# A change to a kernel

A Trainium2 kernel in raw Bass. Each change is traced through the code before it is run; then its result is given, and at the end why.

## The inputs

From the reference program:

~~~python
D_MODEL = 1024
BATCH = 1
SEQ = 256
DEPTH = 2
N_MIXERS = 2
SB_HEADS = 16
SB_HEAD_DIM = D_MODEL // SB_HEADS
SB_BLOCK = 128
RET_HEADS = 4
RET_QK_DIM = D_MODEL // RET_HEADS
RET_V_DIM = 2 * D_MODEL // RET_HEADS
RET_CHUNK = 128
ROPE_BASE = 10000.0
MLP_HIDDEN = 4 * D_MODEL
RMS_EPS = 1e-6
GN_EPS = 1e-6
N_SB_LAYERS = (DEPTH + N_MIXERS - 1) // N_MIXERS
N_RET_LAYERS = DEPTH // N_MIXERS
F32 = jnp.float32
DEPTH_2 = 1
N_META = 16
BLOCK = 128
PAD = BLOCK - N_META
EPS = 1e-6
NEG_INF = -1e30
H_A = 8
DK_A = 128
DV_A = 128
CONV_K = 4
CHUNK = 64
H_B = 8
DH_B = 128
FORGET_BIAS = 2.0
N_KEYS = 128
N_EXPERTS = N_KEYS * N_KEYS
H_P = 8
D_QP = 256
TOPK = 16
PEER_BLOCK = 256
A_QK = H_A * DK_A
A_V = H_A * DV_A
B_W = H_B * DH_B
BRANCH_W = A_V
CONV_CH = 2 * A_QK + A_V
IN_SIZES = (CONV_CH, A_V, H_A, H_A, 3 * B_W, H_B, 2 * D_MODEL)
IN_COLS = 2 * A_QK + 2 * A_V + 2 * H_A + 3 * B_W + H_B + 2 * D_MODEL
_drawn_inputs = setup_inputs
def setup_inputs(seed=0):
    out = dict(first_inputs(seed))
    for name, value in second_inputs(seed + 1).items():
        if name != "x":
            out[name + "_2"] = value
    return out
def setup_inputs(seed=0):
    import zlib
    import numpy as np
    out = dict(_drawn_inputs(seed))
    spreads = {}
    factors = {'norm_mix_2': 4.606,
     'o_norm_a_2': 8.0,
     'q_norm_b_2': 8.0,
     'k_norm_b_2': 8.0,
     'f_bias_2': 4.861,
     'norm_ffn_2': 8.0,
     'peer_wq_2': 4.04,
     'peer_sub_keys_2': 3.98,
     'expert_u_2': 4.446,
     'expert_v_2': 4.003}
    for name, (base, spread) in spreads.items():
        noise = np.random.default_rng([zlib.crc32(name.encode()), seed]).standard_normal(out[name].shape)
        drawn = base * np.exp(spread * noise) if base else spread * noise
        out[name] = jnp.asarray(drawn.astype(out[name].dtype))
    for name, factor in factors.items():
        out[name] = (out[name] * factor).astype(out[name].dtype)
    return out
~~~

## The kernel

This version passes the check below. Parts that the changes do not touch are left out, as marked.

~~~python
from contextlib import ExitStack
import numpy as np
import concourse.bass as bass
from concourse import mybir
F32 = mybir.dt.float32
F32R = mybir.dt.float32r
I32 = mybir.dt.int32
U32 = mybir.dt.uint32
ALU = mybir.AluOpType
ACT = mybir.ActivationFunctionType
AX = mybir.AxisListType.X
P = 128
D = 1024
KD = D // P
S = 256
NT = S // P
META = 16
SM = META + S
# ... lines 19 to 22 left out
HG = 4
# ... lines 24 to 44 left out
TILES = [(0, META), (META, P), (META + P, P)]
AT_ONCE = ("ident", "ones", "from_here", "g_mix0", "g_mix1", "g_mlp0", "g_mlp1", "g_mixer", "g_peer_cols")
# ... lines 47 to 57 left out
def per_partition(v):
    return v.reshape(-1, P).T
def weight_stream(a):
    w_in = a["w_in_2"][0]
    at = np.cumsum([0, CONV_CH, D, H2, H2, CONV_CH, H2, 2 * D])
# ... lines 63 to 78 left out
    where, at = {}, 0
# ... lines 80 to 83 left out
def shape_constants():
    p, f = np.arange(P)[:, None], np.arange(P)[None, :]
    c = {}
    c["ident"] = (p == f)
    c["ones"] = np.ones((P, P))
    c["from_here"] = (p >= f)
    before = (p < f)
# ... lines 91 to 113 left out
def vectors(a):
# ... lines 115 to 124 left out
    rows = {"g_final": a["g_final"], "g_peer": a["norm_ffn_2"][0]}
    v.update({k: np.broadcast_to(x, (P, D)) for k, x in rows.items()})
# ... lines 127 to 130 left out
        self.sem, self.start, self.total = nc.alloc_semaphore(name), {}, 0
# ... lines 132 to 134 left out
    def at(self, stage, k):
        return self.start[stage] + k
class Steps:
    def __init__(self, nc, name):
        self.sem, self.n = nc.alloc_semaphore(name), 0
    def of(self, ins):
        ins.then_inc(self.sem, 1)
        self.n += 1
        return ins
# ... lines 144 to 169 left out
ROW_BUFFER, ROW_TURN, ROW_PRIOR = [], [], []
# ... lines 171 to 184 left out
class Program:
# ... lines 186 to 196 left out
    def place_constants(self, group):
        t = self.place("sb_" + group, [P, self.ins["constants_" + group].shape[1]])
        for name, (rows, at, n) in self.where[group].items():
            self.C[name] = t[0:rows, at:at + n]
        return t
    def memory(self):
        nc = self.nc
        self.top = self.most = (nc.sbuf_base + 63) // 32 * 32
        self.C = {}
        self.psum = nc.alloc_psum_tensor("banks", [P, 8 * BANK], F32)
# ... lines 207 to 283 left out
        at = self.top
        self.d_states = self.place("dS", [P, 2, HG * P])
        self.top = at
        for n in ("dAT", "dA", "dT", "dTT"):
# ... lines 288 to 300 left out
        at = self.top
# ... lines 302 to 305 left out
        at = self.top
# ... lines 307 to 346 left out
    def signals(self):
# ... lines 348 to 363 left out
        self.st, at = {}, 0
# ... lines 365 to 367 left out
        self.freed_v, self.freed_a = s("cols_banks_freed_by_vector"), s("cols_banks_freed_by_scalar")
        self.cols_done_v, self.cols_done_a = s("cols_made_by_vector"), s("cols_made_by_scalar")
        for name, n in COLS:
            if name != "branch_b":
                self.freed_a.plan(name, n // 2 if name in PUT else n)
            if name in PUT or name == "queries":
                self.freed_v.plan(name, n // 2 if name in PUT else n)
            if name in ("mlp_up0", "mlp_up1", "conv", "branch_b"):
                self.cols_done_v.plan(name, n)
            if name in ("mlp_up0", "mlp_up1"):
                self.cols_done_a.plan(name, n)
        self.tile0, self.rows_done = s("rows_tile0_summed"), s("rows_made")
        for name, halves in HALVES.items():
            self.tile0.plan(name, halves)
            self.rows_done.plan(name, halves * NT)
        self.squared_v, self.squared_a = s("squares_summed_by_vector"), s("squares_summed_by_scalar")
        self.rooted = s("roots_made")
        self.diag_v, self.diag_a = s("root_diagonals_by_vector"), s("root_diagonals_by_scalar")
        for name, n in (("sb", NT), ("ret", 1), ("mixer", NT)):
            self.diag_v.plan(name, n)
        self.diag_a.plan("ret", 1)
        self.pieces_scaled = nc.alloc_semaphore("mixer_pieces_scaled")
        self.roots_spread, self.roots_moved = s("rows_of_roots_made"), s("rows_of_roots_moved")
        for signal, other in ((self.roots_spread, "ret"), (self.roots_moved, "mixer")):
            for name in ("sb", other):
                signal.plan(name, 1)
        self.inverse_ready = nc.alloc_semaphore("inverse_squares_ready")
        self.turns_scaled = nc.alloc_semaphore("ret_turns_scaled")
        self.meta_normed = nc.alloc_semaphore("meta_normed")
        self.gained, self.gained_squared = nc.alloc_semaphore("rows_gained"), nc.alloc_semaphore("halves_squared")
        self.mixer_sums, self.final_sums = nc.alloc_semaphore("mixer_sums"), nc.alloc_semaphore("final_sums")
        self.h_normed, self.tokens_ready = nc.alloc_semaphore("h_normed"), nc.alloc_semaphore("tokens_ready")
        for name, n_v, n_a in SQUARES:
            self.squared_v.plan(name, n_v)
            self.squared_a.plan(name, n_a)
        for name, n in ROOTS:
            self.rooted.plan(name, n)
        self.turned, self.turned_hi, self.turned_lo = s("pieces_turned"), s("pieces_hi_made"), s("pieces_lo_made")
        for name, n in TURNED:
            for signal in (self.turned, self.turned_hi, self.turned_lo):
                signal.plan(name, n if name != "mixer" else 4 if signal is self.turned else 1 + n)
        self.sb_put_q, self.sb_put_k = nc.alloc_semaphore("sb_q_put"), nc.alloc_semaphore("sb_k_put")
        (self.sb_log, self.sb_kept, self.sb_capped, self.sb_out_hi) = (
            nc.alloc_semaphore("sb_" + n) for n in ("log_made", "kept", "capped", "out_hi"))
        self.attention = {n: s("attention_" + n) for n in (
            "scores", "moved", "bounded", "exp", "shifted", "differences", "sums", "weights", "values", "outputs")}
        for n, signal in self.attention.items():
            signal.plan("sb", SB_H // 2)
            if n in ("scores", "values"):
                signal.plan("ret", RET_H * (NT if n == "values" else 1))
            if n != "moved":
                signal.plan("fa", H2)
        (self.ret_rotated, self.ret_v_put, self.ret_g_put, self.ret_decayed, self.ret_var, self.ret_root, self.ret_gated) = (nc.alloc_semaphore("ret_" + n) for n in (
            "rotated", "v_put", "gates_put", "decayed", "variance", "root", "gated"))
        (self.small_hi_made, self.small_lo_made, self.small_done, self.lam_exp_b, self.lam_exp_a, self.lam_y, self.lam_soft,
         self.lam_cum, self.lam_eg, self.lam_tail, self.lam_ready, self.tok_turned, self.tok_ready) = (
            nc.alloc_semaphore(n) for n in (
                "small_hi", "small_lo", "small_rows", "lam_exp_b", "lam_exp_a", "lam_y", "lam_soft", "lam_cum", "lam_eg",
                "lam_tail", "lam_ready", "tok_turned", "tok_ready"))
        self.conv_silu = nc.alloc_semaphore("conv_silu")
        self.conv_moved = nc.alloc_semaphore("conv_padded")
        self.rms_sq, self.rms_sums, self.rms_read, self.rms_ready, self.rms_scaled = (
            s(n) for n in ("rms_squares", "rms_sums", "rms_read", "rms_roots", "rms_scaled"))
        for name, squares, n in (("conv", 8, 8), ("outs", 2, 12)):
            self.rms_sq.plan(name, squares)
            for signal in (self.rms_sums, self.rms_read, self.rms_ready, self.rms_scaled):
                signal.plan(name, n)
# ... lines 435 to 441 stand in the diff
            for n, k in names.items():
                self.d[n].plan(group, k)
        self.first_query = len(HALF_BLOCKS) // 2 + 1
        self.half_made, self.fill_moved = nc.alloc_semaphore("halves_made"), nc.alloc_semaphore("half_blocks_moved")
        self.z_gated = nc.alloc_semaphore("z_gated")
        self.fa_turned, self.fa_gain = nc.alloc_semaphore("fa_v_turned"), nc.alloc_semaphore("fa_gain")
        self.fa_v_put = nc.alloc_semaphore("fa_v_cleared_and_put")
        self.branch_hi = nc.alloc_semaphore("branch_hi_made")
        self.branch_lo = nc.alloc_semaphore("branch_lo_made")
        self.y_gated, self.merged = nc.alloc_semaphore("branches_gated"), nc.alloc_semaphore("branches_added")
        self.merged_hi = nc.alloc_semaphore("merged_hi")
        self.v_in = [nc.alloc_semaphore(f"last_v_landed{j}") for j in range(APART)]
        self.first_half = len(HALF_BLOCKS) // 2 + 2
        self.keyed, self.scored = nc.alloc_semaphore("key_products"), nc.alloc_semaphore("key_scores_moved")
        self.uv_in = [nc.alloc_semaphore(f"uv_landed{j}") for j in range(NUV)]
        (self.indexed, self.neg_top, self.gate_exp, self.dots, self.gelu, self.coefs, self.diags, self.added, self.final) = (
            nc.alloc_semaphore(n) for n in ("indices", "neg_top", "gate_exp", "dots", "gelu", "coefs", "diagonals", "rows_added",
                                            "h_final"))
    def attended(self, step, stage, n):
        return self.attention[step].sem, self.attention[step].at(stage, n)
    def bank(self, b, width=BANK):
        return self.psum[:, b * BANK:b * BANK + width]
    def banks(self, first, n, width=BANK):
        return self.psum[:, first * BANK:(first + n) * BANK].rearrange("p (b n) -> p b n", b=n)[:, :, 0:width]
    def sync_blocks(self):
        w, own = self.ins["weights"], N_BLOCKS - AHEAD
        for b in range(own):
            if b == own - 1:
                self.sp.wait_ge(self.rows_done.sem, self.rows_done.at("mix_out", 4))
                self.sync_ahead(own)
                self.sync_ahead(own + 1)
            if b >= SLOTS:
                self.sp.wait_ge(self.lo_made, PARTS * (b - SLOTS + 1))
            self.sp.dma_start(self.raw[b % SLOTS][:, :], w[b]).then_inc(self.block_full[b % SLOTS], 16)
        self.sync_ahead(own + 2)
        self.sync_ahead(own + 3)
    def sync_ahead(self, b):
        j = b - (N_BLOCKS - AHEAD)
        self.sp.dma_start(self.ahead[j][:, :], self.ins["weights"][b]).then_inc(self.ahead_full[j], 16)
    def landing(self, b):
        j = b - (N_BLOCKS - AHEAD)
        if j >= 0:
            return self.ahead[j], (self.ahead_full[j], 16)
        return self.raw[b % SLOTS], (self.block_full[b % SLOTS], 16 * (b // SLOTS + 1))
    def scalar_split(self, b):
        if b >= N_BLOCKS:
            return
        n = BLK // PARTS
        raw, landed = self.landing(b)
        self.act.wait_ge(*landed)
        if b >= SLOTS:
            self.act.wait_ge(self.blocks_read, b - SLOTS + 1)
        for p in range(PARTS):
            f = slice(p * n, (p + 1) * n)
            self.act.activation(self.w_hi[b % SLOTS][:, f], raw[:, f], ACT.Copy).then_inc(self.hi_made, 1)
    def vector_split(self, b, parts=range(PARTS)):
        if b >= N_BLOCKS:
            return
        n = BLK // PARTS
        for p in parts:
            f = slice(p * n, (p + 1) * n)
            self.dve.wait_ge(self.hi_made, PARTS * b + p + 1)
            self.dve.tensor_tensor(self.w_lo[b % SLOTS][:, f], self.landing(b)[0][:, f], self.w_hi[b % SLOTS][:, f],
                                   ALU.subtract).then_inc(self.lo_made, 1)
    def gpsimd_split(self, b, p):
        n = BLK // PARTS
        f = slice(p * n, (p + 1) * n)
# ... lines 509 to 521 left out
    def tensor_cols(self, name, x, width, turned=None, s0=0, s1=None, started=False):
# ... lines 523 to 545 left out
    def tensor_rows(self, name, n_k, x, turned=None, ready=None, between=None):
# ... lines 547 to 605 left out
    def turn_h(self, name, k, t):
        return self.pe.transpose(self.turned_bank(name, k)[:, t * P:(t + 1) * P], self.h[:, t, k * P:(k + 1) * P], self.C["ident"][:, :])
    def scalar_rows(self, name, turned=None, gain=None):
# ... lines 609 to 615 left out
    def vector_rows(self, name, n_k, evac, turned=None, gain=None):
# ... lines 617 to 645 left out
    def scalar_turned(self, name, gain, k0, k1):
        for k in range(k0, k1):
            self.act.wait_ge(self.turned.sem, self.turned.at(name, k + 1))
            self.act.activation(self.x[0][:, k, 0:S], self.turned_bank(name, k), ACT.Copy, scale=gain[:, k:k + 1]).then_inc(self.turned_hi.sem, 1)
# ... lines 650 to 660 left out
    def scalar_put(self, name, dst, width):
        st = self.st[name]
        for s in range(st.n):
            self.act.wait_ge(self.blocks_read, st.first + s + 1)
            self.scalar_split(st.first + s + SLOTS)
            if s % 2 == 1:
                self.act.activation(dst[:, 2 * s:2 * s + 2, :], self.cols_bank(name, s, width), ACT.Copy).then_inc(self.freed_a.sem, 1)
# ... lines 668 to 696 left out
    def vector_diag(self, name, roots):
        self.dve.wait_ge(self.rooted.sem, self.rooted.at(name, 1))
        self.dve.tensor_scalar(self.diag_root[0][:, :], self.C["ident"][:, :], roots[:, 0:1], None, ALU.mult).then_inc(self.diag_v.sem, 1)
    def scalar_diag(self, name, roots):
        self.act.wait_ge(self.rooted.sem, self.rooted.at(name, 2))
        self.act.activation(self.diag_root[1][:, :], self.C["ident"][:, :], ACT.Copy, scale=roots[:, 1:2]).then_inc(self.diag_a.sem, 1)
# ... lines 703 to 705 left out
    def tensor_turn(self, name, rows, pieces):
        for k in range(pieces):
            if k >= 8:
                self.pe.wait_ge(self.turned_lo.sem, self.turned_lo.at(name, k - 7))
            for ap, n, c in rows:
                tr = self.pe.transpose(self.bank(k % 8)[:, c:c + n], ap[:, k * P:(k + 1) * P], self.C["ident"][0:n, 0:n])
# ... lines 712 to 824 left out
    def scalar_stick(self):
# ... lines 826 to 835 left out
        act.activation(self.junk_a[:, 0:S], self.bank(0, S), ACT.Copy, scale=SB_D ** -0.5).then_inc(self.roots_moved.sem, 1)
        qk = self.st["sb_qk"].first
        self.scalar_split(qk + SLOTS)
        for i in range(1, 5):
            c = 2 * (i - 1)
            act.wait_ge(self.blocks_read, qk + 2 * i)
            act.activation(self.sb_qk[:, 8 + c:10 + c, :], self.bank(5).rearrange("p (two n) -> p two n", two=2),
                           ACT.Copy).then_inc(self.sb_put_k, 1)
# ... lines 844 to 863 left out
    def scalar_stick_soft(self, c):
# ... lines 865 to 871 left out
        act.activation(self.sb_z[:, c % 3, :, 0:S], z[:, :, 0:S], ACT.Copy, scale=self.rstd[:, 0:1])
        act.activation(self.sb_z[:, c % 3, :, S:384], z[:, :, S:384], ACT.Copy, scale=self.rstd[:, 1:2]).then_inc(self.attention["moved"].sem, 1)
# ... lines 874 to 880 left out
    def scalar_stick_out(self, c):
        self.act.wait_ge(*self.attended("values", "sb", c + 1))
        self.act.activation(self.sb_o[0][:, c, :], self.bank(2 * (c % 2), S), ACT.Copy).then_inc(self.sb_out_hi, 1)
    def vector_stick(self):
# ... lines 885 to 891 left out
        for t in range(NT):
            dve.tensor_scalar(self.diag_root[t][:, :], self.C["ident"][:, :], self.rstd[:, t:t + 1], None, ALU.mult).then_inc(self.diag_v.sem, 1)
# ... lines 894 to 1070 left out
    def tensor_retention_turn(self, hd):
        pe = self.pe
        pe.wait_ge(self.ret_gated, NT * (hd + 1))
        for i in range(2):
            for j in range(2):
                f = slice((4 * hd + 2 * i + j) * P, (4 * hd + 2 * i + j + 1) * P)
                for t in range(NT):
                    tr = pe.transpose(self.bank(2 + i)[:, j * S + t * P:j * S + (t + 1) * P], self.ret_g[:, t, f], self.C["ident"][:, :])
# ... lines 1079 to 1096 left out
    def scalar_retention(self):
# ... lines 1098 to 1101 left out
        for hd in range(RET_H):
            for gate, dst, func, put in ((0, self.ret_v, ACT.Copy, self.ret_v_put), (1, self.ret_g, ACT.Silu, self.ret_g_put)):
# ... lines 1104 to 1119 left out
    def scalar_retention_turned(self, hd):
        for i in range(2):
            self.act.wait_ge(self.turned.sem, self.turned.at("ret_out", 2 * hd + i + 1))
            self.act.activation(self.ret_o[0][:, 4 * hd + 2 * i:4 * hd + 2 * i + 2, :],
                                self.bank(2 + i).rearrange("p (two n) -> p two n", two=2), ACT.Copy).then_inc(self.turned_hi.sem, 1)
# ... lines 1125 to 1128 left out
        both = self.ret_qk[:, o:o + 4, :].rearrange("p (h two) n -> p h two n", two=2)
# ... lines 1130 to 1229 left out
    def vector_last_rows(self):
# ... lines 1231 to 1261 left out
        for t in range(NT):
            dve.tensor_scalar(self.diag_root[t][:, :], self.C["ident"][:, :], self.mixer_root[:, t:t + 1], None,
                              ALU.mult).then_inc(self.diag_v.sem, 1)
    def scalar_last_rows(self):
# ... lines 1266 to 1269 left out
        act.activation(self.x[0][:, :, 0:META], self.meta_scaled(), ACT.Copy).then_inc(self.turned_hi.sem, 1)
# ... lines 1271 to 1282 left out
        act.activation(self.small[0][:, :, :], self.C["small"].rearrange("p (k n) -> p k n", k=KD), ACT.Copy).then_inc(self.small_hi_made, 1)
# ... lines 1284 to 1295 left out
    def tensor_mixer_pieces(self, pieces):
        for k in pieces:
            for t in range(NT):
                tr = self.pe.transpose(self.mixer_piece(k)[:, t * P:(t + 1) * P], self.hg[:, t, k * P:(k + 1) * P], self.C["ident"][:, :])
        tr.then_inc(self.turned.sem, 1)
    def tensor_mixer_first(self):
# ... lines 1302 to 1304 left out
        for k in range(KD):
            tr = pe.transpose(self.bank(0)[:, k * META:(k + 1) * META], self.meta_rows[:, k * P:(k + 1) * P], self.C["ident"][0:META, 0:META])
# ... lines 1307 to 1322 left out
    def scalar_mixer_norm(self):
        self.act.wait_ge(self.turned.sem, self.turned.at("mixer", 4))
        self.act.activation(self.junk_a[:, 0:S], self.bank(2, S), ACT.Copy).then_inc(self.roots_moved.sem, 1)
        for k in range(KD):
            self.act.wait_ge(self.pieces_scaled, k + 2)
            self.act.activation(self.x[0][:, k, META:SM], self.piece_scaled(k), ACT.Copy).then_inc(self.turned_hi.sem, 1)
# ... lines 1329 to 1359 left out
        at = slice(quarter * QUARTER, quarter * QUARTER + H2)
# ... lines 1361 to 1389 left out
        dve, C, row, step = self.dve, self.C, self.row, self.v_step
# ... lines 1391 to 1424 left out
    def tensor_token_columns(self):
# ... lines 1426 to 1428 left out
        for t, (c, n) in enumerate(TILES):
            for j in range(4):
                o = (4 * t + j) * H2
                tr = pe.transpose(ps[0:n, o:o + H2], self.lam[0:H2, j, c:c + n], self.C["ident"][0:H2, 0:H2])
# ... lines 1433 to 1484 left out
    def scalar_conv(self):
# ... lines 1486 to 1489 left out
        for s in range(st.n):
# ... lines 1491 to 1495 left out
            act.activation(self.conv_in[:, at:at + 2, pad:], self.conv_bank(s), ACT.Copy)
            for sub in range(2):
                j = 2 * s + sub
                moved = act.activation(self.conv_out[:, j, :], self.conv_bank(s)[:, sub, :], ACT.Copy, scale=w[:, j, pad:pad + 1])
# ... lines 1500 to 1548 left out
    def of(self, name, t):
        x = self.d_meta[name][:, :] if t == 0 else self.d_wide[name][:, t - 1, :]
        return x.rearrange("p (h n) -> p h n", h=HG)
    def each(self, constant, n, at=0):
# ... lines 1553 to 1560 left out
    def joined(self, lvl, t, j):
        n = TILES[t][1]
        return self.level_bank(t, j)[:, 0:HG * n // 2].rearrange("p (h b s) -> p h b s", h=HG, s=1 << lvl)
    def whole(self, lvl, t):
        return t > 0 and lvl == self.LEVELS[t] - 1
    def level_count(self, lvl, t):
        return sum(len(self.active(l)) for l in range(1, lvl)) + self.active(lvl).index(t) + 1
# ... lines 1568 to 1590 left out
    def scalar_fill(self, i):
# ... lines 1592 to 1595 left out
        if name == "fa_qkv":
            act.activation(self.fa_qkv[:, c, :], self.bank(FILL_BANK, SM), ACT.Copy).then_inc(self.fill_moved, 1)
        elif name == "delta_z":
            act.activation(self.spent(0)[:, c // HG, c % HG, :], self.bank(FILL_BANK, S), ACT.Silu).then_inc(self.fill_moved, 1)
        else:
            act.activation(self.y[c // KD][:, c % KD, :], self.bank(FILL_BANK, S), ACT.Copy if c // KD else ACT.Sigmoid).then_inc(self.fill_moved, 1)
        if sub:
            self.scalar_split(b + SLOTS)
    def vector_fill(self, i):
        name, s, sub, b = self.fill(i)
        if i and sub == 0:
            self.vector_split(b - 1 + SLOTS)
    def fill_point(self, engine_fill, group, point):
        if (group, point) in FILL_AT:
            engine_fill(FILL_AT[group, point])
    def spent(self, group):
        return self.conv_out[:, :, :].rearrange("p (a g h) n -> p a g h n", a=3, g=2)[:, 0:2, group, :, 0:S]
    def delta_outputs(self):
        return self.conv_out[:, 2 * H2:3 * H2, 0:S]
    def tensor_delta(self, group):
        pe, C, d = self.pe, self.C, self.d
        q, k, v = self.group_qkv(group)
        def wait(name, n):
            pe.wait_ge(d[name].sem, d[name].at(group, n))
        def fill(point):
            self.fill_point(self.tensor_fill, group, point)
        if group == 0:
            pe.wait_ge(self.rows_spread, 16 * 3)
        for j, name in enumerate(("G", "beta", "eG")):
            if j:
                wait("rows_used", j)
            for hh in range(HG):
                h = group * HG + hh
                mm = self.tensor_pick(self.bank(hh, SM), name, h, hh, SM)
            mm.then_inc(d["rows"].sem, 1)
            fill(j)
        wait("rows_used", 3)
        if group == 0:
            pe.wait_ge(self.conv_silu, self.st["conv"].n)
        for t, (c, n) in enumerate(TILES):
            tile = slice(c, c + n)
            kk, qk, kt, vt = (self.bank(b)[0:n, :] for b in range(4))
            if t:
                wait("prod_used", t)
            for hh in range(HG):
                mm = pe.matmul(kk[:, hh * n:(hh + 1) * n], k[:, hh, tile], self.d_kb[:, hh, tile], start=True, stop=True)
                if t:
                    mm = pe.matmul(qk[:, hh * n:(hh + 1) * n], k[:, hh, tile], q[:, hh, tile], start=True, stop=True)
            mm.then_inc(d["prod"].sem, 1)
            if t:
                wait("turn_used", t)
            for hh in range(HG):
                pe.transpose(kt[:, hh * P:(hh + 1) * P], k[:, hh, tile], C["ident"][:, :])
                mm = pe.transpose(vt[:, hh * P:(hh + 1) * P], v[:, hh, tile], C["ident"][:, :])
            mm.then_inc(d["turn"].sem, 1)
            fill(3 + t)
            wait("masked", t + 1)
            back = self.bank(4 + t)[0:n, :]
            for hh in range(HG):
                mm = pe.transpose(back[:, hh * n:(hh + 1) * n], self.of("dAT", t)[:, hh, :], C["ident"][0:n, 0:n])
            mm.then_inc(d["back"].sem, 1)
        fill(6)
        fill(7)
        wait("A", 3)
        for lvl in range(1, 7):
            for t in self.active(lvl):
                n, i, half = TILES[t][1], self.level_count(lvl, t), P // 2
                a, b, tt = self.of("dA", t), self.of("dB", t), self.of("dTT", t)
                turned, ps = self.level_bank(t, 1), self.joined(lvl, t, 0)
                if lvl > 1:
                    wait("T", self.level_count(lvl - 1, t))
                else:
# ... lines 1668 to 1676 stand in the diff
                    if self.whole(lvl, t):
                        mm = pe.matmul(ps[0:half, hh, 0, :], a[half:P, hh, 0:half], tt[half:P, hh, half:P], start=True, stop=True)
                    else:
                        mm = pe.matmul(ps[:, hh], b[:, hh, :], self.second(tt, lvl)[:, hh], start=True, stop=True)
                mm.then_inc(d["M"].sem, 1)
            fill(6 + 2 * lvl)
            for t in self.active(lvl):
                n, i, half = TILES[t][1], self.level_count(lvl, t), P // 2
                m1, tm, pzt = self.of("dM", t), self.of("dT", t), self.joined(lvl, t, 2)
                wait("M1", i)
                for hh in range(HG):
                    if self.whole(lvl, t):
                        mm = pe.matmul(pzt[0:half, hh, 0, :], tm[0:half, hh, 0:half], m1[0:half, hh, 0:half], start=True, stop=True)
                    else:
                        mm = pe.matmul(pzt[:, hh], tm[:, hh, :], m1[:, hh, 0:n // 2].rearrange("p (b s) -> p b s", s=1 << lvl),
                                       start=True, stop=True)
                mm.then_inc(d["Z"].sem, 1)
            fill(7 + 2 * lvl)
        wait("T", 15)
        H = [slice(hh * P, (hh + 1) * P) for hh in range(HG)]
        for t, (c, n) in enumerate(TILES):
            tile, tt = slice(c, c + n), self.of("dTT", t)
            St = self.d_states[:, 1 - t % 2, :]
            right = self.d_bv[0:n, t, :]
            if t:
                ks = self.bank(0)
                wait("state", t)
                for hh in range(HG):
                    mm = pe.matmul(ks[:, H[hh]], k[:, hh, tile], St[:, H[hh]], start=True, stop=True)
                mm.then_inc(d["ks"].sem, 1)
                fill(19 + 2 * t)
                wait("rhs", t)
                right = self.d_rhs[:, :]
            pv = self.bank(1)[0:n, :]
            for hh in range(HG):
                mm = pe.matmul(pv[:, H[hh]], tt[:, hh, :], right[:, H[hh]], start=True, stop=True)
            mm.then_inc(d["pv"].sem, 1)
            fill(20 + 2 * t)
            wait("vn", t + 1)
            if t < 2:
                ps = self.bank(2)
                for hh in range(HG):
                    mm = pe.matmul(ps[:, H[hh]], self.d_ktail[0:n, t, H[hh]], self.d_vn[0:n, H[hh]], start=True, stop=True)
                mm.then_inc(d["sp"].sem, 1)
            if t:
                po, xc = self.bank(3 + t), slice(c - META, c - META + n)
                for hh in range(HG):
                    pe.matmul(po[:, H[hh]], St[:, H[hh]], self.d_qe[:, hh, xc], start=True, stop=False)
                    mm = pe.matmul(po[:, H[hh]], self.d_vn[:, H[hh]], self.d_attn[:, t - 1, H[hh]], start=False, stop=True)
                mm.then_inc(d["po"].sem, 1)
        fill(25)
    def level_bank(self, t, j):
        if t == 0:
            return self.bank(6)[0:META, 2 * HG * META * (j > 0) + HG * META * (j == 2):]
        return self.bank(3 * (t - 1) + j)
    def scalar_delta(self, group):
        act, d = self.act, self.d
        def fill(point):
            self.fill_point(self.scalar_fill, group, point)
        fill(0)
        for c, n in TILES:
            act.wait_ge(d["rows_used"].sem, d["rows_used"].at(group, 1))
            act.activation(self.d_gam[0:n, :, c:c + n], self.d_gam[0:n, :, c:c + n], ACT.Exp).then_inc(d["gam"].sem, 1)
        fill(1)
        fill(2)
        for t, (c, n) in enumerate(TILES):
            act.wait_ge(d["turn"].sem, d["turn"].at(group, t + 1))
            for hh in range(HG):
                h, f = group * HG + hh, slice(hh * P, (hh + 1) * P)
                act.activation(self.d_ktail[0:n, t, f], self.bank(2)[0:n, f], ACT.Copy, scale=self.token_scalar(t, 3, h))
                made = act.activation(self.d_bv[0:n, t, f], self.bank(3)[0:n, f], ACT.Copy, scale=self.token_scalar(t, 0, h))
            made.then_inc(d["turn_used"].sem, 1)
            fill(3 + t)
            act.wait_ge(d["back"].sem, d["back"].at(group, t + 1))
            act.activation(self.of("dA", t), self.bank(4 + t)[0:n, 0:HG * n].rearrange("p (h n) -> p h n", h=HG),
                           ACT.Copy).then_inc(d["A"].sem, 1)
        fill(6)
        fill(7)
        for lvl in range(1, 7):
# ... lines 1756 to 1766 stand in the diff
        for t, (c, n) in enumerate(TILES):
            if t:
                fill(19 + 2 * t)
            act.wait_ge(d["pv"].sem, d["pv"].at(group, t + 1))
            if t == 2:
                act.wait_ge(d["po"].sem, d["po"].at(group, 1))
            act.activation(self.d_vn[0:n, :], self.bank(1)[0:n, :], ACT.Copy).then_inc(d["vn"].sem, 1)
            fill(20 + 2 * t)
        fill(25)
    def vector_delta(self, group):
        dve, d, step = self.dve, self.d, self.v_step
        q, k, v = self.group_qkv(group)
        last = self.d_last
        def wait(name, n):
            dve.wait_ge(d[name].sem, d[name].at(group, n))
        def fill(point):
            self.fill_point(self.vector_fill, group, point)
        rows = self.banks(0, HG, SM)
        wait("rows", 1)
        for t, (c, n) in enumerate(TILES):
            for hh in range(HG):
                g = dve.tensor_scalar(self.d_gam[0:n, hh, c:c + n], self.bank(hh)[0:n, c:c + n],
                                      self.token_scalar(t, 1, group * HG + hh), 0.0, ALU.subtract, ALU.min)
                if (t, hh) != (2, HG - 1):
                    step.of(g)
        g.then_inc(d["rows_used"].sem, 1)
        if group == 0:
            for i in CONV_FILLS:
                self.vector_fill(i)
        fill(0)
        wait("rows", 2)
        dve.tensor_tensor(self.d_kb[:, :, :], k, rows, ALU.mult).then_inc(d["rows_used"].sem, 1)
        fill(1)
        wait("rows", 3)
        for t, (c, n) in enumerate(TILES):
            step.of(dve.tensor_copy(last[:, :, t:t + 1], rows[:, :, c + n - 1:c + n]))
        dve.tensor_tensor(self.d_qe[:, :, :], q[:, :, META:SM], rows[:, :, META:SM], ALU.mult).then_inc(d["rows_used"].sem, 1)
        fill(2)
        dve.wait_ge(step.sem, step.n)
        for t, (c, n) in enumerate(TILES):
            tile = slice(c, c + n)
            kk, qk = (self.bank(b)[0:n, :] for b in range(2))
            at = self.of("dAT", t)
            wait("prod", t + 1)
            wait("gam", t + 1)
            first = dve.tensor_tensor(at, kk[:, 0:HG * n].rearrange("p (h n) -> p h n", h=HG), self.d_gam[0:n, :, tile], ALU.mult)
            if t == 0:
                first.then_inc(d["prod_used"].sem, 1)
                wait("prod_used", 1)
            else:
                step.of(first)
                dve.wait_ge(step.sem, step.n)
            dve.tensor_tensor(at, at, self.each("earlier", n), ALU.mult).then_inc(d["masked"].sem, 1)
            if t:
                x = self.d_attn[:, t - 1, :].rearrange("p (h n) -> p h n", h=HG)
                dve.tensor_tensor(x, qk[:, :].rearrange("p (h n) -> p h n", h=HG), self.d_gam[0:n, :, tile],
                                  ALU.mult).then_inc(d["prod_used"].sem, 1)
                wait("prod_used", t + 1)
                dve.tensor_tensor(x, x, self.each("not_later", P), ALU.mult).then_inc(d["attn"].sem, 1)
            fill(3 + t)
            wait("masked", t + 1)
            step.of(dve.tensor_tensor(self.of("dTT", t), at, self.each("next", n), ALU.mult))
            dve.wait_ge(step.sem, step.n)
            dve.tensor_tensor(self.of("dTT", t), self.each("ident", n), self.of("dTT", t), ALU.subtract).then_inc(d["T0"].sem, 1)
        fill(6)
        fill(7)
        for lvl in range(1, 7):
            fill(6 + 2 * lvl)
            for t in self.active(lvl):
                i = self.level_count(lvl, t)
                tt, pzt = self.second(self.of("dTT", t), lvl), self.joined(lvl, t, 2)
                if self.whole(lvl, t):
                    tt, pzt = (x[0:P // 2] for x in (tt, pzt))
                wait("Z", i)
                wait(*(("T", self.level_count(lvl - 1, t)) if lvl > 1 else ("T0", t + 1)))
                dve.tensor_tensor(tt, tt, pzt, ALU.subtract).then_inc(d["T"].sem, 1)
            fill(7 + 2 * lvl)
        H = [slice(hh * P, (hh + 1) * P) for hh in range(HG)]
        for t, (c, n) in enumerate(TILES):
            St, new = self.d_states[:, 1 - t % 2, :], self.d_states[:, t % 2, :]
            if t:
                ks = self.bank(0)
                wait("ks", t)
                wait("turn_used", 3)
                for hh in range(HG):
                    x = dve.scalar_tensor_tensor(self.d_rhs[:, H[hh]], ks[:, H[hh]], self.token_scalar(t, 2, group * HG + hh),
                                                 self.d_bv[:, t, H[hh]], ALU.mult, ALU.add)
                x.then_inc(d["rhs"].sem, 1)
                fill(19 + 2 * t)
            ps = self.bank(2)
            if t == 0:
                wait("sp", 1)
                dve.tensor_copy(new, ps).then_inc(d["state"].sem, 1)
                fill(20)
                continue
            if t == 1:
                wait("sp", 2)
                wait("state", 1)
                for hh in range(HG):
                    x = dve.scalar_tensor_tensor(new[:, H[hh]], St[:, H[hh]], last[:, hh, t:t + 1], ps[:, H[hh]], ALU.mult, ALU.add)
                x.then_inc(d["state"].sem, 1)
            po, xc = self.bank(3 + t), slice(c - META, c - META + n)
            fill(20 + 2 * t)
            wait("po", t)
            dve.tensor_copy(self.delta_outputs()[:, group * HG:(group + 1) * HG, xc],
                            po[:, :].rearrange("p (h n) -> p h n", h=HG)).then_inc(d["out"].sem, 1)
        fill(25)
    def gpsimd_delta(self, group):
        pool, d, step = self.pool, self.d, self.g_step
        def wait(name, n):
            pool.wait_ge(d[name].sem, d[name].at(group, n))
        wait("prod_used", 3)
        for lvl in range(1, 7):
            for t in self.active(lvl):
                if self.whole(lvl, t):
# ... lines 1882 to 1888 stand in the diff
    OUT_FILLS = {1: 41, 3: 42, 5: 43, 7: 44, 9: 45, 10: 46, 11: 47}
    def out_squares(self, c):
        i, hd = c // 4, 2 * (c % 4)
        if i == 2:
            return self.spent(1)[:, hd // HG, hd % HG:hd % HG + 2, :], S
        return self.fa_sq[:, i, hd:hd + 2, :], SM
    def tensor_outs(self):
        pe, C = self.pe, self.C
        v = self.fa_qkv[:, 2 * H2:3 * H2, :]
        j = 0
        pe.wait_ge(self.fill_moved, 24)
        pe.wait_ge(self.d["out"].sem, self.d["out"].at(1, 2))
        for t, (c, n) in enumerate(TILES):
            for half in range(2):
                ps = self.bank(j)[0:n, :]
                for hh in range(4):
                    tr = pe.transpose(ps[:, hh * P:(hh + 1) * P], v[:, 4 * half + hh, c:c + n], C["ident"][:, :])
                tr.then_inc(self.fa_turned, 1)
                j += 1
        self.tensor_fill(BETWEEN_FILLS[0])
        pe.wait_ge(self.fa_v_put, 1 + 6)
        for c in range(12):
            pe.wait_ge(self.rms_sq.sem, self.rms_sq.at("outs", 1 if c < 4 else 2))
            if c >= 3:
                pe.wait_ge(self.rms_read.sem, self.rms_read.at("outs", c - 2))
            self.tensor_sums(self.out_squares(c)[0], c, self.out_squares(c)[1])
            if c in self.OUT_FILLS:
                self.tensor_fill(self.OUT_FILLS[c])
    def scalar_outs(self):
        act, out = self.act, self.delta_outputs()
        act.wait_ge(self.d["out"].sem, self.d["out"].at(1, 2))
        act.activation(self.spent(1), out.rearrange("p (a h) n -> p a h n", a=2), ACT.Square)
        self.scalar_fill(BETWEEN_FILLS[0])
        act.wait_ge(self.rms_sq.sem, self.rms_sq.at("outs", 1))
        act.activation(self.fa_sq[:, 1], self.fa_qkv[:, H2:2 * H2, :], ACT.Square).then_inc(self.rms_sq.sem, 1)
        act.preload_act_table_set(LN_EXP)
        for c in range(12):
            squares, width = self.out_squares(c)
            self.scalar_roots("outs", squares, c, width, 1.0 / DH)
            if c > 8:
                self.scalar_branch_hi(c - 9)
            if c in self.OUT_FILLS:
                self.scalar_fill(self.OUT_FILLS[c])
        self.scalar_branch_hi(3)
    def scalar_branch_hi(self, c):
        heads = slice(2 * c, 2 * c + 2)
        self.act.wait_ge(self.rms_scaled.sem, self.rms_scaled.at("outs", 8 + c + 1))
        self.act.activation(self.branch[0][0][:, heads, :], self.delta_outputs()[:, heads, :], ACT.Copy).then_inc(self.branch_hi, 1)
    def vector_branch_lo(self, c):
        heads = slice(2 * c, 2 * c + 2)
        self.dve.wait_ge(self.branch_hi, c + 1)
        self.dve.tensor_tensor(self.branch[0][1][:, heads, :], self.delta_outputs()[:, heads, :], self.branch[0][0][:, heads, :],
                               ALU.subtract).then_inc(self.branch_lo, 1)
    def vector_outs(self):
        dve, C, ws = self.dve, self.C, self.stat[:, 0:1]
        out, z = self.delta_outputs(), self.spent(0)
        dve.tensor_scalar(ws, C["q_norm"][:, 0:1], DH ** -0.5, None, ALU.mult).then_inc(self.fa_gain, 1)
        q = self.fa_qkv[:, 0:H2, :]
        dve.wait_ge(self.d["out"].sem, self.d["out"].at(1, 2))
        dve.tensor_tensor(self.fa_sq[:, 0], q, q, ALU.mult).then_inc(self.rms_sq.sem, 1)
        j = 0
        for t, (c, n) in enumerate(TILES):
            for half in range(2):
                dve.wait_ge(self.fa_turned, j + 1)
                if t == 0:
                    dve.wait_ge(self.fa_v_put, 1 + j)
                dve.tensor_copy(self.fa_v[0:n, t, half * 512:half * 512 + 512], self.bank(j)[0:n, :]).then_inc(self.fa_v_put, 1)
# ... lines 1956 to 1981 left out
    def tensor_forgetting(self):
        pe, C = self.pe, self.C
        q, k = self.fa_qkv[:, 0:H2, :], self.fa_qkv[:, H2:2 * H2, :]
        for i in range(H2 + 2):
# ... lines 1986 to 2014 left out
            if 0 <= h < H2:
# ... lines 2016 to 2018 left out
                for t in range(NT):
                    for j in range(t + 2):
                        c, n = TILES[j]
                        tr = pe.transpose(self.bank(4 + t)[0:n, j * P:(j + 1) * P], self.fa_x[:, h % 2, t, c:c + n], C["ident"][:, :])
# ... lines 2023 to 2036 left out
    def scalar_forgetting(self):
        act, fs = self.act, self.fa_stat
        for i in range(H2 + 3):
# ... lines 2040 to 2046 left out
            if h >= 0:
                act.wait_ge(*self.attended("outputs", "fa", h + 1))
                act.activation(self.branch[1][0][:, h, 0:S], self.spent(1)[:, h // HG, h % HG, :], ACT.Copy).then_inc(self.branch_hi, 1)
            h = i - 1
            if 0 <= h < H2:
# ... lines 2052 to 2054 left out
                for t in range(NT):
                    ps = self.bank(4 + t)
                    act.activation(self.fa_p[0:META, 2 * t, :], ps[0:META, 0:P], ACT.Copy)
                    p = act.activation(self.fa_p[:, 2 * t + 1:3 * t + 2, :], ps[:, P:(t + 2) * P].rearrange("p (a b) -> p a b", b=P), ACT.Copy)
# ... lines 2059 to 2062 left out
        dve, C, step, fs = self.dve, self.C, self.v_step, self.fa_stat
# ... lines 2064 to 2111 left out
    def scalar_merge(self):
        act, st = self.act, self.st["branch_b"]
        act.activation(self.y[1][:, :, :], self.y[1][:, :, :], ACT.Sigmoid).then_inc(self.gates_b, 1)
        for s in range(st.n):
# ... lines 2116 to 2119 left out
            act.activation(self.branch[0][0][:, 2 * s:2 * s + 2, :], self.y[0][:, 2 * s:2 * s + 2, :], ACT.Copy).then_inc(self.merged_hi, 1)
# ... lines 2121 to 2199 left out
    def tensor_row(self, n):
# ... lines 2201 to 2208 left out
        for half in range(2):
            f = slice(D + half * BANK, D + (half + 1) * BANK)
            mm = pe.matmul(self.bank(2 * t + half), self.diag[:, k, :], self.uv[ROW_BUFFER[n]][:, f],
                           start=(u < NT and k == 0), stop=(u >= UNITS - NT and k == TOPK - 1), skip_group_check=True)
            if n == UNITS * TOPK - 1 and half == 0:
# ... lines 2214 to 2217 left out
    def scalar_experts(self):
        act, st = self.act, self.st["queries"]
        self.scalar_squares("peer", self.tokens[:, 1, :])
        def scored(s):
            act.wait_ge(self.keyed, s + 2)
            for t in range(NT):
                act.wait_ge(self.rooted.sem, self.rooted.at("peer", t + 1))
                act.activation(self.scores[:, t, s * 2 * KEYS:(s + 1) * 2 * KEYS], self.bank(SCORE_BANK[s])[:, t * 2 * KEYS:(t + 1) * 2 * KEYS],
                               ACT.Copy, scale=self.rstd[:, t:t + 1]).then_inc(self.scored, 1)
        def first_scored(j, t):
            act.wait_ge(self.keyed, j + 1)
            act.wait_ge(self.rooted.sem, self.rooted.at("peer", t + 1))
            act.activation(self.scores[:, t, j * KEYS:(j + 1) * KEYS], self.bank(SCORE_BANK[j])[:, t * KEYS:(t + 1) * KEYS], ACT.Copy,
                           scale=self.rstd[:, t:t + 1]).then_inc(self.scored, 1)
        for s in range(st.n):
# ... lines 2233 to 2235 left out
            act.activation(self.queries[:, s % 2, 1, :], self.query_bank(s, 1), ACT.Copy).then_inc(self.freed_a.sem, 1)
# ... lines 2237 to 2259 left out
    def scalar_group(self, u, g, k0, k1):
# ... lines 2261 to 2264 left out
        for k in range(k0, k1):
# ... lines 2266 to 2268 left out
            act.activation(self.diag[:, k, :], self.C["ident"][:, :], ACT.Copy, scale=self.coef[:, u, k:k + 1]).then_inc(self.diags, 1)
# ... lines 2270 to 2315 left out
    def vector_sum(self, t):
        for half in range(2):
            f = slice(half * BANK, (half + 1) * BANK)
            if t == NT - 1 and half == 0:
# ... lines 2320 to 2322 left out
            self.dve.tensor_tensor(self.h[:, t, f], self.h[:, t, f], self.bank(2 * t + half), ALU.add).then_inc(self.final, 1)
    CHOICE = ("halves", "pairs", "index")
    def vector_choose(self, u, part):
# ... lines 2326 to 2356 left out
        if u == UNITS - 1:
            two = self.half_twice
            then(dve.tensor_scalar(two[:, :, :], self.half_index[:, :, TOPK - APART:TOPK], 2.0, None, ALU.mult))
            for half in range(2):
                if half:
                    then(dve.tensor_scalar(two[:, 1, :], two[:, 1, :], 1.0, None, ALU.add))
                then(dve.scalar_tensor_tensor(self.index_apart[:, half, :], two[:, 0, :], float(KEYS), two[:, 1, :], ALU.mult, ALU.add))
# ... lines 2364 to 2373 left out
    def vector_dots(self, u, k0, k1):
        dve, t = self.dve, u % NT
        for k in range(k0, k1):
            n = u * TOPK + k
            rows = self.uv[ROW_BUFFER[n]][:, 0:D]
            dve.wait_ge(self.uv_in[ROW_BUFFER[n]], 16 * ROW_TURN[n])
            dve.tensor_tensor_reduce(rows, rows, self.tokens[:, t, :], 1.0, 0.0, ALU.mult, ALU.add,
# ... lines 2381 to 2390 left out
    def gpsimd_experts(self):
# ... lines 2392 to 2410 left out
        for half in range(2):
            for j in range(APART):
                n = UNITS * TOPK - APART + j
                if half == 0:
                    pool.wait_ge(self.added, ROW_PRIOR[n] + 1)
                pool.indirect_dma_start(self.uv[ROW_BUFFER[n]][:, half * D:(half + 1) * D], None, halves,
                                        bass.IndirectOffsetOnAxis(ap=self.index_apart[:, half, j:j + 1], axis=0)).then_inc(
                                            self.v_in[j] if half else self.uv_in[ROW_BUFFER[n]], 16)
    def sync_program(self):
# ... lines 2420 to 2422 left out
        rows = self.out.rearrange("o (t p) d -> t p (o d)", p=P)
        for t in range(NT):
            for half in range(2):
                f = slice(half * BANK, (half + 1) * BANK)
                sp.wait_ge(self.final, 2 * t + half + 1)
                sp.dma_start(rows[t][:, f], self.h[:, t, f]).then_inc(self.stored, 16)
# ... lines 2429 to 2439 left out
        for group in range(2):
# ... lines 2441 to 2460 left out
        for group in range(2):
# ... lines 2462 to 2483 left out
        for group in range(2):
# ... lines 2485 to 2498 left out
        for group in range(2):
# ... lines 2500 to 2519 left out
    for group, names in groups.items():
# ... lines 2521 to 2533 left out
~~~

## The check

Each version is built for the chip and then run in the instruction-level simulator with its race detector on. The run must end, and the outputs must be finite and agree with the reference within bounds. A version can fail by a data race, a semaphore race, a deadlock, NaN or inf, wrong values, a read of memory that it has not written, or a refusal by the build. The simulator fills memory that was never written with NaN and refuses most reads of bytes that still belong to an earlier tile.

## Change 1, to the kernel above

~~~diff
--- before.py
+++ after.py
@@ -435,7 +435,7 @@
         self.gates_b = nc.alloc_semaphore("second_gates")
         self.rows_spread = nc.alloc_semaphore("rows_spread")
         names = {"rows": 3, "rows_used": 3, "gam": 3, "prod": 3, "prod_used": 3, "turn": 3, "turn_used": 3, "masked": 3, "attn": 2,
-                 "back": 3, "A": 3, "T0": 3, "B": 13, "M": 15, "M1": 15, "Z": 15, "T": 15, "ks": 2,
+                 "back": 3, "A": 3, "T0": 3, "B": 13, "M": 30, "M1": 15, "Z": 15, "T": 15, "ks": 2,
                  "rhs": 2, "pv": 3, "vn": 3, "sp": 2, "po": 2, "state": 2, "out": 2}
         self.d = {n: s("d_" + n) for n in names}
         for group in range(2):
@@ -1668,9 +1668,10 @@
                     wait("T0", t + 1)
                 for hh in range(HG):
                     if self.whole(lvl, t):
-                        pe.transpose(turned[0:half, hh * half:(hh + 1) * half], tt[0:half, hh, 0:half], C["ident"][0:half, 0:half])
+                        mm = pe.transpose(turned[0:half, hh * half:(hh + 1) * half], tt[0:half, hh, 0:half], C["ident"][0:half, 0:half])
                     else:
-                        pe.transpose(turned[:, hh * n:(hh + 1) * n], tt[:, hh, :], C["ident"][0:n, 0:n])
+                        mm = pe.transpose(turned[:, hh * n:(hh + 1) * n], tt[:, hh, :], C["ident"][0:n, 0:n])
+                mm.then_inc(d["M"].sem, 1)
                 if not self.whole(lvl, t):
                     wait("B", i)
                 for hh in range(HG):
@@ -1756,11 +1757,12 @@
             for t in self.active(lvl):
                 n, i, whole = TILES[t][1], self.level_count(lvl, t), self.whole(lvl, t)
                 rows, cols = (P // 2, P // 2) if whole else (n, n)
-                act.wait_ge(d["M"].sem, d["M"].at(group, i))
+                act.wait_ge(d["M"].sem, d["M"].at(group, 2 * i - (t > 0)))
+                act.activation(self.of("dT", t)[0:rows, :, 0:cols],
+                               self.level_bank(t, 1)[0:rows, 0:HG * cols].rearrange("p (h n) -> p h n", h=HG), ACT.Copy)
+                act.wait_ge(d["M"].sem, d["M"].at(group, 2 * i))
                 act.activation(self.of("dM", t)[0:rows, :, 0:n // 2],
-                               self.level_bank(t, 0)[0:rows, 0:HG * n // 2].rearrange("p (h n) -> p h n", h=HG), ACT.Copy)
-                act.activation(self.of("dT", t)[0:rows, :, 0:cols],
-                               self.level_bank(t, 1)[0:rows, 0:HG * cols].rearrange("p (h n) -> p h n", h=HG),
+                               self.level_bank(t, 0)[0:rows, 0:HG * n // 2].rearrange("p (h n) -> p h n", h=HG),
                                ACT.Copy).then_inc(d["M1"].sem, 1)
             fill(6 + 2 * lvl)
             fill(7 + 2 * lvl)
@@ -1882,7 +1884,7 @@
                     continue
                 n = TILES[t][1]
                 if lvl > 1:
-                    wait("M", self.level_count(lvl - 1, t))
+                    wait("M", 2 * self.level_count(lvl - 1, t))
                 else:
                     wait("A", t + 1)
                 pool.tensor_tensor(self.of("dB", t), self.of("dA", t), self.each("merge", n, lvl * P), ALU.mult).then_inc(d["B"].sem, 1)
~~~

### Trace

1. The hunks, in the diff's order.
   - `names`: "M" is planned at 30 per group, formerly 15.
   - `tensor_delta`: the last transpose into `turned` (`level_bank(t, 1)`) now increments d["M"]; the increment after the M matmuls stays.
   - `scalar_delta`: the dT copy (bank j=1) moves ahead of the dM copy (bank j=0). It waits for M at `2 * i - (t > 0)`; dM waits for `2 * i` and carries the M1 increment.
   - `gpsimd_delta`: the wait before rebuilding dB becomes `2 * level_count(lvl - 1, t)`.

2. Does the plan match the increments? `level_count` runs over `active(l)`, whose definition is left out. The passing constants give 15 for M, M1, Z and T, and 13 for B. That fits tile 0 active at three levels and tiles 1 and 2 at six: 3 + 6 + 6 = 15, with two whole cases skipping B. Each (lvl, t) now increments M once after its transposes and once after its matmuls: 15 × 2 = 30. Group 0 spans 1..30 and group 1 spans 31..60, through `start[stage] + k`. Both `whole` branches assign `mm`, so the new `then_inc` always has a transpose to sit on.

3. M values by hand, group 0.
   - Level 1, t=0: i=1, transposes 1, matmuls 2.
   - Level 1, t=1: i=2, values 3 and 4. Level 1, t=2: i=3, values 5 and 6.
   - Level 4, only t=1 and t=2 active: 9 counts precede, so i=10 gives 19 and 20, and i=11 gives 21 and 22.
   - Level 6, t=2: i=15, values 29 and 30.
   
   Scalar waits for 2·i on t=0, and for 3, 5, 19, 21 and 29 on the others before dT. These are the transpose increments. All increments come from TensorE, and the Trainium skill's TensorE page states that matmuls complete in program order, with a transpose being a matmul in transpose mode. Value 3 therefore cannot be met by any other increment, and the increment on the last transpose covers all four heads.

4. Can scalar read a bank that TensorE is writing? After transposes for t=1, TensorE waits for B and writes `joined(lvl, 1, 0)`, that is `level_bank(1, 0)` = bank 0. Scalar reads `level_bank(1, 1)` = bank 1. For t=2 the pair is banks 3 and 4. Four heads of 128 columns are 512 fp32, one exact bank, so a transpose does not spill over. For t=0, all three pieces lie in bank 6: j=0 at column 0, j=1 at column 128, j=2 at 192. An early read there would meet the M matmuls in the same bank and quadrant, which the skill's PSUM page says is an error even at different columns. The expression `2 * i - (t > 0)` gives 2·i for t=0, so the read comes after both. While scalar handles t=1, TensorE may be on t=2 in banks 4 and 3, still disjoint. No collision here.

5. When is bank 1 overwritten next? The following transposes for t=1 stand behind `wait("T", level_count(lvl - 1, t))`. Vector makes T after `wait("Z", i)`, Z comes after `wait("M1", i)`, and M1 is on scalar's second copy. ScalarE is strict FIFO, per the skill; the dT copy has no increment of its own but precedes the M1 copy in that queue. Completion of an earlier copy matters for dT's readers too: the original likewise put its sole increment on the second of two ACT copies, and here the additional wait for 2·i only spaces them further. Z for t=0 writes bank 6 only after M1, so its copies are past.

6. Does the early dT write overtake a reader? dT is read as `tm` by the Z matmuls. At level lvl the write is released by transposes that waited for T of lvl-1, hence for Z of lvl-1, which was the last reader. At level 1 in group 1, TensorE had already passed `wait("T", 15)` of group 0, so all group 0 Z matmuls ended. The M matmuls that may now run alongside the write read dA, dB and dTT, not dT: `b[:, hh, :]`, `second(tt, lvl)`, and `a[half:P, ...]` in the whole case. As for overlaps, `d_states` starts at the same top as the loop placing "dAT", "dA", "dT", "dTT"; the loop body is left out. States are written by vector after `wait("sp", 1)`, behind T at 15, so they do not coincide with this phase.

7. Is dM still safe? It is written after M reaches 2·i, with both matmuls and transposes of that tile complete, the same point as formerly. Its previous reader, Z of lvl-1, is ordered through T as in step 6. M1 now fires from the dM copy itself, and Z waits for it.

8. Does Pool rebuild dB too early? At level 2, t=1, `level_count(1, 1)` = 2, so it waits for 4, the matmul increment that last read dB. At level 4, t=2: `level_count(3, 2)` = 9, wait 18. An undoubled count would have released it early; the doubled one is right. At level 1 it waits for A.

9. Could the added wait close a cycle? TensorE after transposes waits only for B; Pool's B needs M of the previous level or A, never scalar's dT copy of the current level. Scalar's order over t equals TensorE's order, and its fills stay after the t loop, as TensorE's do. No circular wait follows. Vector's printed delta code has no wait on M, nor has `tensor_delta`. Other printed waits use different semaphores.

10. Operands: the moved copies keep their shapes, 64×64 per head when whole and 128×128 otherwise, fp32 views unchanged in kind. In the whole case `rows, cols` = 64, 64 matches the transposes' `turned[0:half, hh * half:...]`, so the copy reads only written columns.

11. Forecast: the riskiest new access is scalar's read of the transposes while TensorE writes M. It is closed by separate banks for t>0 and by `- (t > 0)` for tile 0 in bank 6. Counts agree in every printed user of M, so the version is expected to pass, with the left-out placement as the remaining doubt.

Verdict before the run: it passes the check (chance of passing: 92 in 100).

### Result

The version passed the check.

## Why change 1 passed

A near version failed with a data race:

~~~text
PsumBankConflict: PSUM bank conflict (core 0): Activation READ(banks) and the earlier PE WRITE(banks) both use PSUM bank 6, partitions 0-31, and nothing orders them: the earlier instruction is PE instruction #5081 and engine Activation is only synchronized with PE instructions through #5077.
Prior Instruction I-6045 :  PE Matmult out=[dt.float32@banks_set+3096:[[4096, 16], [1, 8]]] in=[dt.float32@dTTm_124_set+50:[[64, 16], [4, 4], [1, 2]], dt.float32@dBm_112_set+48:[[64, 16], [1, 16]]] start_tensor_calc=True stop_tensor_calc=True tile_size=(32, 32) tile_position=(0, 0)  update:S[d_M]++1
[cut]
~~~

From that version to this one:

~~~diff
--- before.py
+++ after.py
@@ -1758,5 +1758,5 @@
                 n, i, whole = TILES[t][1], self.level_count(lvl, t), self.whole(lvl, t)
                 rows, cols = (P // 2, P // 2) if whole else (n, n)
-                act.wait_ge(d["M"].sem, d["M"].at(group, 2 * i - 1))
+                act.wait_ge(d["M"].sem, d["M"].at(group, 2 * i - (t > 0)))
                 act.activation(self.of("dT", t)[0:rows, :, 0:cols],
                                self.level_bank(t, 1)[0:rows, 0:HG * cols].rearrange("p (h n) -> p h n", h=HG), ACT.Copy)
~~~

The most fragile place is tile 0. For it `level_bank` puts all three pieces in bank 6, with M at column 0 and the transposes at column 128. The new early increment follows the transposes, and TensorE then writes M into that same bank.

The line that keeps it right is `act.wait_ge(d["M"].sem, d["M"].at(group, 2 * i - (t > 0)))`. For t=0 it waits for 2·i, after both the transposes and the M matmuls. Tiles 1 and 2 may start at 2·i−1 because their M goes to banks 0 and 3 and their transposes to banks 1 and 4.

The near version had `2 * i - 1` for every tile. At level 1, tile 0, that is 1, the transposes alone. Its message names a PE write at offset 3096 = 6·512 + 24, the 8 columns of head 3's M product, carrying `S[d_M]++`, against an Activation read of bank 6. Activation was synchronized through #5077 and the write is #5081, which fits four unordered M matmuls.

The deciding rule is bank and quadrant, not address. The PSUM page of the Trainium skill states it, and the message applies it to partitions 0-31.

The trace in hindsight. The forecast was right, and step 4 decided it: it predicted the near version's bank 6 conflict.

Step 10 says "128×128 otherwise"; tile 0's dT copy is 16×16 per head, since `rows, cols` is `(n, n)` with n=16. The dM copy does not fit the figure either: outside the whole case it is `rows` by `n // 2`, which is 128×64 per head for tiles 1 and 2 and 16×8 for tile 0.

Step 5 says the wait for 2·i "only spaces them further"; for tile 0 both waits are 2·i, so nothing is spaced. The ScalarE order it cites still carries the case.

Steps 2 and 6 rested on left-out lines (`active`, the placement loop). The clean run settles the counts and placement for the simulator; a run on the chip is not run.

To carry over. When a semaphore increment is moved ahead so that a reader may start between two TensorE writes, check for each tile whether the second write falls in the same PSUM bank and quadrant as the read; separate columns do not suffice.
